# A change to a kernel

A Trainium2 kernel in raw Bass. Each change is traced through the code before it is run; then its result is given, and at the end why.

## The inputs

From the reference program:

~~~python
D_MODEL = 1024
BATCH = 1
SEQ = 256
DEPTH = 2
GRID_W = 64
CTX_LEN = 256
N_MIXERS = 2
N_A_LAYERS = (DEPTH + 1) // 2
N_B_LAYERS = DEPTH // 2
D_FF = 2816
N_MOD = 9
EPS = 1e-6
ROPE_BASE = 10000.0
Q_BLOCK = 128
NEG_INF = -1e30
A_HEADS = 8
A_HEAD_DIM = 64
A_V_DIM = 2 * A_HEAD_DIM
A_QKV_COLS = 3 * A_HEADS * A_V_DIM
A_WIDTH = A_HEADS * A_V_DIM
B_Q_HEADS = 16
B_KV_HEADS = 4
B_HEAD_DIM = 64
B_GROUP = B_Q_HEADS // B_KV_HEADS
B_QKV_COLS = (B_Q_HEADS + 2 * B_KV_HEADS) * B_HEAD_DIM
B_WIDTH = B_Q_HEADS * B_HEAD_DIM
WINDOW = 128
BAND_BLOCK = 128
HEAD_DIM = 64
NORM_EPS = 1e-6
RWKV_HEADS = 8
RWKV_WIDTH = RWKV_HEADS * HEAD_DIM
RWKV_DECAY_RANK = 64
RWKV_ICLR_RANK = 64
RWKV_GATE_RANK = 128
RWKV_GN_EPS = 64e-5
NSA_Q_HEADS = 8
NSA_KV_GROUPS = 2
NSA_CMP_LEN = 32
NSA_CMP_STRIDE = 16
NSA_CMP_HIDDEN = 256
NSA_SEL_BLOCK = 64
NSA_SEL_TOPN = 16
NSA_WINDOW = 512
NSA_FORCE_SCORE = 1e9
SWA_Q_HEADS = 8
SWA_KV_HEADS = 2
SWA_WINDOW = 128
REL_BUCKETS = 32
PEER_HEADS = 8
def setup_inputs(seed=0):
    out = dict(first_inputs(seed))
    for name, value in second_inputs(seed + 1).items():
        if name != "x":
            out[name + "_2"] = value
    return out
def setup_inputs(seed=0):
    import zlib
    import numpy as np
    out = dict(_drawn_inputs(seed))
    spreads = {}
    factors = {'b_q_gain': 6.371,
     'b_k_gain': 6.087,
     'b_sink': 8.0,
     'ln2_w_2': 3.203,
     'lnf_w_2': 2.844,
     'rwkv_k_k_2': 4.841,
     'rwkv_ln_w_2': 4.67,
     'rwkv_ln_b_2': 4.17,
     'nsa_pe_k_2': 7.796,
     'swa_sinks_2': 7.122}
    for name, (base, spread) in spreads.items():
        noise = np.random.default_rng([zlib.crc32(name.encode()), seed]).standard_normal(out[name].shape)
        drawn = base * np.exp(spread * noise) if base else spread * noise
        out[name] = __import__('jax').numpy.asarray(drawn.astype(out[name].dtype))
    for name, factor in factors.items():
        out[name] = (out[name] * factor).astype(out[name].dtype)
    return out
~~~

## The kernel

This version passes the check below. Parts that the changes do not touch are left out, as marked.

~~~python
import math
from contextlib import ExitStack
import numpy as np
import concourse.bass as bass
from concourse import mybir
P = 128
F32 = mybir.dt.float32
F32R = mybir.dt.float32r
U32 = mybir.dt.uint32
I32 = mybir.dt.int32
ALU = mybir.AluOpType
ACT = mybir.ActivationFunctionType
AX = mybir.AxisListType.X
D = 1024
DC = D // P
LAT, CTX = 256, 256
TOK = LAT + CTX
# ... lines 18 to 24 left out
A_HEADS = 8
# ... lines 26 to 30 left out
CH = 64
# ... lines 32 to 38 left out
W_TILE = 16
W_SLOTS = 3
GROUP = W_TILE // 2
SPLITS = 4
HALF = FC // 2
HALF_GROUPS = HALF * (2 * DC + DC) // GROUP
GATED_GROUPS = 2 * HALF * DC // GROUP
ABREAST = 4
assert GROUP == DC
# ... lines 48 to 54 stand in the diff
PARTNERS = [32 * b + 16 * a + i for a in range(2) for b in range(2) for i in range(16)]
B_COLS = [D, D + P, *range(0, D, P)]
B_ORDER = [8 * (c // 4) + 4 * x + c % 4 for c in range(8) for x in range(2)]
N_ORDER = [4 * x + u for u in range(4) for x in range(2)]
def by_head(order, a, axis, width=HD):
# ... lines 60 to 62 left out
def weight_plan():
    plan = []
    def add(name, layer, row, col, width=1):
        if len(plan) % W_TILE + width > W_TILE:
            while len(plan) % W_TILE:
                plan.append(None)
        plan.append((name, layer, row, col, width))
        plan.extend(["+"] * (width - 1))
    def align():
        while len(plan) % W_TILE:
            plan.append(None)
    def ffn(which, layer):
        align()
        for part in range(0, FC, HALF):
            if part == 0:
                columns = ABREAST_OF(which, layer)
                for k in range(DC):
                    for half, j in columns:
                        add(f"ffn_{which}_wi", layer, k * P, half * FF + j * P)
                    while len(plan) % GROUP:
# ... lines 83 to 86 left out
            for j in range(part or ABREAST, part + HALF):
# ... lines 88 to 90 left out
            for m in range(DC):
                for f in range(part, part + HALF):
# ... lines 93 to 103 left out
    for half in range(2):
# ... lines 105 to 117 left out
    square("b_w_o", 0, range(0, D, P), abreast=4)
    ffn("post", 1)
    align()
# ... lines 121 to 128 stand in the diff
        for name in ("nsa_ck", "nsa_cv"):
            for k in range(16):
                add(name + "_w1", l, k * P, 0, 2)
        square("nsa_ck_w2", l, [0], 2 * P)
        square("nsa_cv_w2", l, [0], 2 * P)
        for k in range(DC):
            add("w_in", l, k * P, IN["nvw"], 2)
        square("w_in", l, range(IN["sq"], IN["sv"], P))
        square("w_in", l, [IN["sv"]])
        square("w_in", l, range(IN["gates"], IN["gates"] + D, P))
        align()
        for m in range(DC):
            for i, name in enumerate(("w_br_a", "w_br_b", "w_br_c")):
                if i:
                    square("w_in", l, [IN["gates"] + i * D + m * P])
# ... lines 144 to 152 left out
    while len(plan) % W_TILE:
        plan.append(None)
    return plan
PLAN = weight_plan()
ASIDE = {PLAN.index((*first, width)) // W_TILE + i: at + i
         for l in range(2) for first, width, at, n in ((("nsa_ck_w1", l, 0, 0), 2, 0, 3), (("peer_wq", l, 0, 0), 1, 3, 6))
         for i in range(n)}
IN_RING = [n for n in range(len(PLAN) // W_TILE) if n not in ASIDE]
NTH = {n: i for i, n in enumerate(IN_RING)}
# ... lines 162 to 240 left out
class Signal:
    def __init__(self, sem, unit=1):
        self.sem, self.unit, self.seen = sem, unit, {}
    def due(self, eng, n=1):
        self.seen[id(eng)] = self.seen.get(id(eng), 0) + n
        return self.unit * self.seen[id(eng)]
class Ring:
    def __init__(self, full, free, bufs):
        self.full, self.free, self.bufs = full, free, bufs
        self.claimed, self.taken = 0, 0
    def given_back(self, n=1):
        return max(self.claimed + n - len(self.bufs), 0)
# ... lines 253 to 256 left out
    def claim(self):
        self.claimed += 1
        return self.bufs[(self.claimed - 1) % len(self.bufs)]
# ... lines 260 to 262 left out
def model_kernel(nc, wstream, adastream, adafirst, cond, cond_cols, vecs, consts, onehots, tokens, peer_uv, out):
    ctx = ExitStack()
    with ctx:
        def sem(name):
            return ctx.enter_context(nc.semaphore(name))
        def sb(name, shape, dt=F32):
            return ctx.enter_context(nc.sbuf_tensor(name, shape, dt))
        def signal(name, unit=1):
# ... lines 271 to 276 stand in the diff
        ada_t = sb("ada_t", [P, 2, D])
        cst = sb("cst", [P, N_CONST])
        vec = sb("vec", [P, N_VEC])
# ... lines 280 to 284 left out
        with ExitStack() as split:
            def part(name, *shape):
                return split.enter_context(nc.sbuf_tensor(name, [P, *shape], F32R))
            h_hi, h_lo = part("h_hi", DC, TOK), part("h_lo", DC, TOK)
            w_hi, w_lo = part("w_hi", SPLITS, GROUP * P), part("w_lo", SPLITS, GROUP * P)
            hid_hi, hid_lo = part("hid_hi", HALF, TOK), part("hid_lo", HALF, TOK)
        with ExitStack() as split:
            part("under_bias", 16 * 3 * P)
            merged_hi = part("merged_hi", DC, LAT)
            part("under_w", 2 * SPLITS * GROUP * P)
# ... lines 295 to 300 stand in the diff
            at, width = CONST_AT[name]
            w = w or width
            return cst[:, at + i * w:at + (i + 1) * w]
        def v(name, i=0, w=1):
            at = VEC_AT[name][0] + i
            return vec[:, at:at + w]
        ident, ones, bones = const("ident"), const("ones"), const("bones")
        eps = const("eps")
        class Carve:
            def __init__(self, at=0):
                self.at = at
            def __call__(self, *shape):
                n = int(np.prod(shape))
                a = arena[:, self.at:self.at + n]
# ... lines 315 to 329 left out
        w_full = [sem(f"w_full{i}") for i in range(W_SLOTS)]
        aside_full = [sem(f"aside_full{i}") for i in range(9)]
        aside = [arena[:, ARENA - (i + 1) * W_TILE * P:ARENA - i * W_TILE * P] for i in range(3)]
# ... lines 333 to 342 left out
        xn_ready = signal("xn_ready")
# ... lines 344 to 346 left out
        h_ready = signal("h_ready")
        hid_ready = signal("hid_ready")
        act_chain, dve_chain, pool_chain = sem("act_chain"), sem("dve_chain"), sem("pool_chain")
        D_ = ring("psd", [ps[:, i, :] for i in range(4)])
        A_ = ring("psa", [ps[:, 4 + i, :] for i in range(4)])
        phases = {}
        def end_phase(eng):
            n = phases[id(eng)] = phases.get(id(eng), 0) + 1
            eng.drain().then_inc(phase_done, 1)
            eng.wait_ge(phase_done, 4 * n)
        class Stepper:
# ... lines 358 to 365 left out
            def reached(self, n):
                self.eng.wait_ge(self.chain, n)
        IN_ROWS = (3, 4, 5)
        class Weights:
            def __init__(self, pe):
                self.pe, self.at, self.owed, self.tile, self.used = pe, 0, 0, None, 0
            def next(self, *key, width=1):
                while PLAN[self.at] in (None, "+"):
                    self.at += 1
                assert PLAN[self.at] == (*key, width), (PLAN[self.at], key, width)
                tile, b = divmod(self.at, W_TILE)
                if self.tile != tile:
                    self.wait_for(*key, width=width)
                    if self.tile is not None and self.tile not in ASIDE:
                        self.owed += 1
                    if ASIDE.get(self.tile) in IN_ROWS:
                        self.used += 1
                    self.tile = tile
                self.at += 1
                return self.standing(*key, width=width)
            def standing(self, *key, width=1):
                tile, b = divmod(PLAN.index((*key, width)), W_TILE)
                if tile in ASIDE:
                    return aside[ASIDE[tile]][:, b * P:(b + width) * P]
                return wt[:, NTH[tile] % W_SLOTS, b * P:(b + width) * P]
            def wait_for(self, *key, width=1):
                tile = PLAN.index((*key, width)) // W_TILE
                if tile in ASIDE:
                    self.pe.wait_ge(aside_full[ASIDE[tile]], 16 * (key[1] + 1))
                else:
                    self.pe.wait_ge(w_full[NTH[tile] % W_SLOTS], 16 * (NTH[tile] // W_SLOTS + 1))
            def go_to(self, *key, width=1):
                self.at = PLAN.index((*key, width))
            def go_on_behind(self, *key, owed, width=1):
                self.go_to(*key, width=width)
                self.tile, self.owed = self.at // W_TILE, owed
# ... lines 402 to 408 left out
            def mm(o, lhsT, rhs, start=True, stop=True, inc=None, **kw):
                ins = pe.matmul(o, lhsT, rhs, start=start, stop=stop, **kw)
                if inc is not None:
                    ins.then_inc(inc, 1)
                elif W.used and not start:
                    ins.then_inc(aside_used, 1)
                    W.used -= 1
                elif W.owed and not start:
                    ins.then_inc(w_free, 1)
                    W.owed -= 1
                return ins
            return mm
        def pe_project(pe, W, mm, name, l, cols, T, ring_of, src, parts_ready=False):
            for n, c in enumerate(cols):
                r = ring_of(n)
                pe.wait_ge(r.free, r.given_back())
# ... lines 425 to 431 stand in the diff
            pe.wait_ge(A_.free, A_.given_back())
            bank = A_.claim()
            for k in range(DC):
# ... lines 435 to 451 left out
        def dve_scaled(dve, step, k, T, l, which):
            for r in range(T // LAT):
                seg = slice(r * LAT, (r + 1) * LAT)
                step(dve.tensor_scalar(hT[:, k, seg], xT[:, k, seg], mod[:, l, (3 * which + 1) * DC + k, r:r + 1], None,
                                       ALU.mult))
        def pe_parts(pe, mm, T, idle=0, square=square_of, summed=SUMMED):
# ... lines 458 to 487 left out
        def dve_normed_chunk(dve, dst, k, seg, gain):
            return dve.scalar_tensor_tensor(out=dst, in0=xT[:, k, seg], scalar=gain, in1=rstd[:, seg],
                                            op0=ALU.mult, op1=ALU.mult)
# ... lines 491 to 497 stand in the diff
                ins = act.activation(seg, seg, ACT.Identity, bias=mod[:, l, 3 * which * DC + k, r:r + 1],
                                     scale=mod[:, l, (3 * which + 1) * DC + k, r:r + 1])
            return ins
        def dve_residual(dve, step, m, l, which, T, last, nxt=None, square=square_of, summed=SUMMED):
            dve.wait_ge(D_.full, D_.filled())
            bank = D_.take()
            for r in range(T // LAT):
                seg = xT[:, m, r * LAT:(r + 1) * LAT]
                ins = dve.scalar_tensor_tensor(out=seg, in0=bank[:, r * LAT:(r + 1) * LAT],
                                               scalar=mod[:, l, (3 * which + 2) * DC + m, r:r + 1], in1=seg,
# ... lines 508 to 519 left out
        SPLIT_END = 2 * DC * TOK + 2 * SPLITS * GROUP * P
# ... lines 521 to 532 left out
        h_hi_ready = signal("h_hi_ready")
        raw_ready = signal("raw_ready")
        def groups_of(name, layer, cols, col=0):
            first = PLAN.index((name, layer, 0, col, 1))
            assert first % W_TILE == 0
            return range(first // GROUP, first // GROUP + cols // P * DC // GROUP)
        def raw_group(g):
            return wt[:, NTH[g // 2] % W_SLOTS, (g % 2) * GROUP * P:(g % 2 + 1) * GROUP * P]
        class SplitHi:
# ... lines 542 to 545 left out
            def ahead(self):
                if self.left:
                    g = self.left.pop(0)
                    n = NTH[g // 2]
                    self.act.wait_ge(w_full[n % W_SLOTS], 16 * (n // W_SLOTS + 1))
                    self.act.wait_ge(split_ring.free, split_ring.given_back())
                    hi, _ = split_ring.claim()
                    self.act.activation(hi, raw_group(g), ACT.Copy).then_inc(w_hi_ready.sem, 1)
        split_done = [0]
        class SplitLo:
# ... lines 556 to 559 left out
            def ahead(self):
                if self.left:
                    g = self.left.pop(0)
                    self.dve.wait_ge(w_hi_ready.sem, w_hi_ready.due(self.dve))
                    hi, lo = split_ring.bufs[split_done[0] % SPLITS]
# ... lines 565 to 572 left out
        class SplitWeights:
            def __init__(self, pe, W):
                self.pe, self.W, self.group, self.owed = pe, W, None, 0
            def next(self, *key, width=1):
                W = self.W
                while PLAN[W.at] in (None, "+"):
                    W.at += 1
                assert PLAN[W.at] == (*key, width), (PLAN[W.at], key)
                group, b = divmod(W.at, GROUP)
                if self.group != group:
                    self.pe.wait_ge(split_ring.full, split_ring.filled())
                    self.bufs = split_ring.take()
                    if self.group is not None:
                        self.owed += 1
                    self.group = group
                W.at += 1
                return [w[:, b * P:(b + width) * P] for w in self.bufs]
            def mm(self, o, pairs, start, stop, inc):
                for i, (a, b) in enumerate(pairs):
                    ins = self.pe.matmul(o, a, b, start=start and i == 0, stop=stop and i == len(pairs) - 1)
                if inc is not None:
                    ins.then_inc(inc, 1)
                elif self.owed and not start:
                    ins.then_inc(split_ring.free, 1)
                    self.owed -= 1
# ... lines 598 to 607 left out
        def pe_by_chunk(pe, SW, columns, T, key, before=lambda k: None, amid=lambda k: None, behind=lambda k: None, early=lambda: None):
            def high(k, c, bank):
                hi, lo = SW.next(*key(k, c))
                SW.mm(bank[:, 0:T], ((hi, h_hi[:, k, 0:T]), (lo, h_hi[:, k, 0:T])), k == 0, False, None)
                return hi
            for k in range(DC - 1):
                before(k)
                pe.wait_ge(h_hi_ready.sem, h_hi_ready.due(pe))
# ... lines 616 to 620 left out
                pe.wait_ge(h_ready.sem, h_ready.due(pe))
# ... lines 622 to 626 left out
            pe.wait_ge(h_hi_ready.sem, h_hi_ready.due(pe))
            for i in range(0, len(columns), 2):
                ws = [high(k, c, bank) for c, _, bank in columns[i:i + 2]]
                if i == 0:
                    pe.wait_ge(h_ready.sem, h_ready.due(pe))
# ... lines 632 to 669 left out
        def dve_low(dve, k, T):
            dve.wait_ge(h_hi_ready.sem, h_hi_ready.due(dve))
            dve.tensor_tensor(h_lo[:, k, 0:T], hT[:, k, 0:T], h_hi[:, k, 0:T].bitcast(F32),
                              ALU.subtract).then_inc(h_ready.sem, 1)
        def dve_xn(dve, k, T):
            dve.tensor_tensor(hT[:, k, 0:T], xT[:, k, 0:T], rstd[:, 0:T], ALU.mult).then_inc(xn_ready.sem, 1)
# ... lines 676 to 739 left out
        def act_first_norm(act, step, groups, T):
# ... lines 741 to 743 left out
            def tokens(k):
                act.wait_ge(xn_ready.sem, xn_ready.due(act))
                act.wait_ge(mod_set, k + 1)
                step(modulate(act, 0, 0, T, k))
                act.activation(h_hi[:, k, 0:T], hT[:, k, 0:T], ACT.Copy).then_inc(h_hi_ready.sem, 1)
# ... lines 749 to 761 left out
        def act_split_norm(act, groups, l, sub, T, abreast=False):
            weights = SplitHi(act, groups, BEGUN, BEGUN)
            for k in range(DC):
                act.wait_ge(xn_ready.sem, xn_ready.due(act))
                for r in range(T // LAT):
                    seg = slice(r * LAT, (r + 1) * LAT)
                    ins = act.activation(h_hi[:, k, seg], hT[:, k, seg], ACT.Identity,
                                         bias=mod[:, l, 3 * sub * DC + k, r:r + 1])
                ins.then_inc(h_hi_ready.sem, 1)
# ... lines 771 to 773 left out
        def dve_split_norm(dve, step, groups, l, sub, T, abreast=False):
            weights = SplitLo(dve, step, groups, BEGUN, BEGUN)
            dve.wait_ge(rstd_ready.sem, rstd_ready.due(dve))
            for k in range(DC + 2):
                if k < DC:
                    if k == DC - 1:
                        dve_scaled(dve, step, k, T, l, sub)
                    dve.tensor_tensor(hT[:, k, 0:T], hT[:, k, 0:T], rstd[:, 0:T], ALU.mult).then_inc(xn_ready.sem, 1)
                if k >= 2:
                    j = k - 2
                    dve.wait_ge(h_hi_ready.sem, h_hi_ready.due(dve))
                    for r in range(T // LAT):
                        seg = slice(r * LAT, (r + 1) * LAT)
# ... lines 787 to 789 left out
                    ins.then_inc(h_ready.sem, 1)
# ... lines 791 to 799 left out
        def pe_ffn(pe, W, mm, which, l, T, idle=0, first=False):
            SW = SplitWeights(pe, W)
# ... lines 802 to 841 left out
        def act_ffn(act, step, which, l, sub, T, following, first=False):
# ... lines 843 to 854 left out
            def hidden(j):
                act.wait_ge(raw_ready.sem, raw_ready.due(act))
                act.activation(hid_hi[:, j, 0:T], hid_raw[:, 0:T], ACT.Copy).then_inc(hid_hi_ready.sem, 1)
# ... lines 858 to 876 left out
        def dve_ffn(dve, step, which, l, sub, T, following, ada=(), nxt=None, first=False):
# ... lines 878 to 881 left out
            def raw():
# ... lines 883 to 926 left out
        def pool_swapped(pool, n):
            for i in range(n):
                pool.wait_ge(qn_ready.sem, qn_ready.due(pool))
                qn, turned = qn_bufs[i % 2], swap_bufs[i % 2]
                for a in range(4):
                    src, dst = (slice(32 * b, 32 * b + 32) for b in (a, a ^ 1))
                    pool.dma_start(turned[dst, :], qn[src, :]).then_inc(swapped[i % 2].sem, 16)
        def act_squared(act, step, T):
# ... lines 935 to 938 left out
            raw, sq = raw_ring.claim(), sqh_ring.claim()
            act.activation(raw[:, 0:T], bank[:, 0:T], ACT.Copy).then_inc(raw_ring.full, 1)
# ... lines 941 to 952 left out
        def dve_normed(dve, step, i, out_, gain, T):
            dve.wait_ge(raw_ring.full, raw_ring.filled())
            dve.wait_ge(rs_ring.full, rs_ring.filled())
            raw, r, qn = raw_ring.take(), rs_ring.take(), qn_bufs[i % 2]
# ... lines 957 to 965 left out
        def dve_turned(dve, step, i, out_):
            dve.wait_ge(swapped[i % 2].sem, swapped[i % 2].due(dve))
            o, turned = out_[:, 0:LAT], swap_bufs[i % 2]
# ... lines 969 to 972 left out
        def pe_a_qkv(pe, W, mm):
            SW = SplitWeights(pe, W)
# ... lines 975 to 1060 left out
        A_UNITS = [(h, q) for q in range(4) for h in range(A_HEADS)]
        LAG = 3
        U = Carve()
        a_probs = [U(2, TOK) for _ in range(3)]
        a_mixed = [U(TOK) for _ in range(3)]
        turned = [U(4, P) for _ in range(4)]
# ... lines 1067 to 1077 left out
        SA, SB, SN = Attention("a"), Attention("b"), Attention("n")
        def keys_of(q):
            return (0, TOK) if q < QT else (LAT, TOK)
        def pe_a_attend(pe, W, mm):
            n = len(A_UNITS)
            for i in range(n + LAG + 1):
                if i < n:
                    h, q = A_UNITS[i]
                    k0, k1 = keys_of(q)
                    if i >= 2:
                        pe.wait_ge(SA.raised, i - 1)
# ... lines 1089 to 1093 left out
                if LAG <= i < n + LAG:
# ... lines 1095 to 1097 left out
                    pe.wait_ge(SA.even, u + 1)
                    for j in range((k1 - k0) // P):
                        ins = pe.transpose(t[:, j * P:(j + 1) * P], a[:, j * P:(j + 1) * P], ident)
                    ins.then_inc(SA.turned, 1)
                if i > LAG:
# ... lines 1103 to 1106 left out
                    pe.wait_ge(SA.kept, u + 1)
                    if u >= 2:
                        pe.wait_ge(SA.stored, u - 1)
# ... lines 1110 to 1115 left out
            pe.wait_ge(SA.stored, n)
# ... lines 1117 to 1128 left out
        def act_a_attend(act, step):
            n = len(A_UNITS)
            for i in range(n + LAG):
                if i >= LAG:
# ... lines 1133 to 1135 left out
                    act.wait_ge(SA.turned, u + 1)
                    act.activation(turned[u % 4][:, 0:w // P, :],
                                   turn_banks[u % 2][:, 0:w].rearrange("p (a b) -> p a b", b=P),
                                   ACT.Copy).then_inc(SA.kept, 1)
                if i < n:
                    k0, k1 = keys_of(A_UNITS[i][1])
                    w = k1 - k0
                    act.wait_ge(SA.peaked, i + 1)
# ... lines 1144 to 1146 left out
                    ins.then_inc(SA.raised, 1)
                if n <= i < n + 2:
                    h = i - n
                    act.wait_ge(SA.stored, A_UNITS.index((h, 3)) + 1)
                    act_head_square(act, step, h)
        def dve_a_attend(dve, step):
            n = len(A_UNITS)
            for i in range(n + LAG + 2):
                if i < n:
                    k0, k1 = keys_of(A_UNITS[i][1])
                    dve.wait_ge(SA.scored, i + 1)
                    dve.tensor_reduce(nmax[:, i % 8, :], a_banks[i % 2][:, :, 0:k1 - k0], AX, ALU.max,
                                      negate=True).then_inc(SA.peaked, 1)
                if 1 <= i < n + 1:
                    u = i - 1
                    rs = rsum[:, u % 8, :]
                    dve.wait_ge(SA.raised, u + 1)
                    dve.reciprocal(rs, rs).then_inc(a_inverse, 1)
                if i >= LAG + 2:
                    x = i - LAG - 2
                    h, q = A_UNITS[x]
                    dve.wait_ge(SA.valued, x + 1)
                    dve.tensor_copy(oT[:, h, q * P:(q + 1) * P], value_banks[x % 2][:, 0:P]).then_inc(SA.stored, 1)
                if 2 <= i < n + 2:
# ... lines 1171 to 1175 left out
                    dve.scalar_tensor_tensor(out=a[:, 0:w], in0=p[:, 0, 0:w], scalar=rs[:, 0:1], in1=p[:, 1, 0:w],
                                             op0=ALU.mult, op1=ALU.add).then_inc(SA.even, 1)
# ... lines 1178 to 1184 left out
        def pe_a_out(pe, W, mm):
            SW = SplitWeights(pe, W)
# ... lines 1187 to 1189 left out
        def act_a_out(act, step):
            weights = SplitHi(act, with_next(groups_of("a_w_o", 0, D), ffn_groups("post", 0)), ahead=1)
            for h in range(A_HEADS + 1):
# ... lines 1193 to 1202 left out
                if h >= 1:
                    act.wait_ge(raw_ready.sem, raw_ready.due(act))
                    act.activation(h_hi[:, h - 1, :], oT[:, h - 1, :], ACT.Copy).then_inc(h_hi_ready.sem, 1)
# ... lines 1206 to 1213 left out
        def dve_a_out(dve, step):
            weights = SplitLo(dve, step, with_next(groups_of("a_w_o", 0, D), ffn_groups("post", 0)), ahead=1)
            for h in range(A_HEADS + 1):
# ... lines 1217 to 1223 left out
                if h >= 1:
                    dve.wait_ge(h_hi_ready.sem, h_hi_ready.due(dve))
                    dve.tensor_tensor(h_lo[:, h - 1, :], oT[:, h - 1, :], h_hi[:, h - 1, :].bitcast(F32),
                                      ALU.subtract).then_inc(h_ready.sem, 1)
# ... lines 1228 to 1251 left out
        def pe_b_qkv(pe, W, mm):
            SW = SplitWeights(pe, W)
# ... lines 1254 to 1300 left out
        def pe_b_attend(pe, W, mm):
            n = len(B_PAIRS)
            for i in range(n + LAG + 1):
# ... lines 1304 to 1311 left out
                if LAG <= i < n + LAG:
# ... lines 1313 to 1321 left out
                    ins.then_inc(SB.turned, 1)
# ... lines 1323 to 1333 left out
        def act_b_attend(act):
            n = len(B_PAIRS)
            for i in range(n + LAG):
                if i >= LAG:
                    u = i - LAG
                    act.wait_ge(SB.turned, u + 1)
                    act.activation(b_turned[u % 3], ps[:, 4:6].rearrange("p x (a b) -> p x a b", b=P),
                                   ACT.Copy).then_inc(SB.kept, 1)
                if i < n:
                    sv = sinkv[:, i % 8]
                    act.wait_ge(SB.peaked, i + 1)
# ... lines 1345 to 1348 left out
        def dve_b_attend(dve, step):
            step(dve.tensor_scalar(sink_neg, v("b_sink", 0, B_HEADS), -1.0, None, ALU.mult))
            n = len(B_PAIRS)
            for i in range(n + LAG + 2):
                if i < n:
                    u, q = B_PAIRS[i]
                    sv, sink = sinkv[:, i % 8], sink_neg[:, 2 * u:2 * u + 2]
                    dve.wait_ge(SB.scored, i + 1)
# ... lines 1357 to 1361 left out
                if i >= LAG + 2:
                    x = i - LAG - 2
                    ux, qx = B_PAIRS[x]
                    dve.wait_ge(SB.valued, x + 1)
                    dve.tensor_copy(oB[:, ux, qx * P:(qx + 1) * P], value_banks[x % 2][:, 0:P]).then_inc(SB.stored, 1)
                if i < n:
                    step.reached(top)
                    step.reached(step.mark(dve.tensor_tensor(sv[:, 0, :], sv[:, 0, :], sink, ALU.min)))
                    dve.tensor_tensor(sv[:, 2, :], sv[:, 0, :], sink, ALU.subtract).then_inc(SB.peaked, 1)
# ... lines 1371 to 1380 left out
        def pool_b_attend(pool):
            for w in range(len(B_PAIRS)):
                pool.wait_ge(b_inverse, w + 1)
                if w >= 3:
                    pool.wait_ge(SB.turned, w - 2)
# ... lines 1386 to 1388 left out
        B0 = 16 * 3 * P
# ... lines 1390 to 1421 left out
            bank = D_.take()
            dve.tensor_copy(dst, bank[:, 0:w]).then_inc(D_.free, 1)
        def slot(n, k=1):
# ... lines 1425 to 1431 stand in the diff
        pprev, iclr, gate, kk, bonus, sqk, kmod = fm(8), fm(9), fm(10), fm(11), fm(12), fm(13), fm(14)
        rt, kt, at_, bt = pcum, pinv, pprev, iclr
        vtok, atok, btok, ktok = (slot(n).rearrange("p (t f) -> p t f", t=2) for n in (15, 11, 0, 1))
# ... lines 1435 to 1441 left out
        ROWS = [slice(i * CH, (i + 1) * CH) for i in range(2)]
# ... lines 1443 to 1454 left out
        to_act = signal("to_act")
        to_dve = signal("to_dve")
        def by_group(tok, t):
# ... lines 1458 to 1464 stand in the diff
                        pe.wait_ge(A_.free, A_.given_back())
                        mm(A_.claim()[:, 0:LAT], w[r, m * P:(m + 1) * P], zs[r, z, :]).then_inc(A_.full, 1)
# ... lines 1467 to 1476 stand in the diff
            for m in range(RC):
                pe.wait_ge(A_.free, A_.given_back())
                mm(A_.claim()[:, 0:LAT], bones, sqk[:, m]).then_inc(A_.full, 1)
            for n in (3, 8, 9, 10, 11):
                project(n)
# ... lines 1482 to 1487 left out
            pe.wait_ge(A_.free, A_.claimed)
            nsa_bank[l, 0] = A_.bufs[(A_.claimed + 3) % 4]
# ... lines 1490 to 1512 stand in the diff
            for m in range(RC):
                act.wait_ge(A_.full, A_.filled())
                bank = A_.take()
# ... lines 1516 to 1531 stand in the diff
                    step(dve.tensor_copy(raw[:, 1:], bank[:, 0:LAT]))
                    dve.sem_inc(D_.free, 1)
                    z = zs[:, n, :]
# ... lines 1535 to 1540 stand in the diff
            for m in range(RC):
                step(dve.tensor_scalar(kk[:, m], zk[:, m], v("k_k", l * RC + m), None, ALU.mult))
            step(dve.tensor_tensor(sqk, kk, kk, ALU.mult))
# ... lines 1544 to 1549 left out
            step(dve.tensor_tensor(pprev, lcum, ld, ALU.subtract))
# ... lines 1551 to 1580 left out
        class NsaColumns:
# ... lines 1582 to 1596 left out
            def project(self, steps):
                for _ in range(steps):
                    if self.done % DC == 0:
                        self.pe.wait_ge(N_.free, N_.given_back())
                        self.bank = N_.claim()
                    self.step(self.bank)
# ... lines 1603 to 1609 left out
        def pe_rwkv_core(pe, W, mm, l):
# ... lines 1611 to 1653 left out
            def first(t):
# ... lines 1655 to 1723 left out
        def act_rwkv_core(act, step, l):
            def tokens(dst):
                for t in range(2):
                    act.wait_ge(A_.full, A_.filled())
                    bank = A_.take()
                    act.activation(dst[:, t], bank, ACT.Copy).then_inc(A_.free, 1)
# ... lines 1730 to 1743 left out
            def nsa_query(n):
                act.wait_ge(N_.full, l * len(NSA_COLS) + n + 1)
                act.activation(fN[:, n, :], nsa_bank[l, n][:, 0:LAT], ACT.Copy, scale=SCALE).then_inc(N_.free, 1)
# ... lines 1747 to 1770 left out
            for t in range(2):
                for c in range(2):
                    act.wait_ge(A_.full, A_.filled())
                    bank = A_.take()
                    act.activation(xat[:, :, t, c * CH:(c + 1) * CH],
                                   bank[:, 0:4 * CH].rearrange("p (u j) -> p u j", j=CH), ACT.Copy).then_inc(A_.free, 1)
# ... lines 1777 to 1841 left out
        def pe_rwkv_out(pe, W, mm, l):
            project = nsa_columns[l].project
# ... lines 1844 to 2041 left out
        def act_nsa_in(act, step, l):
# ... lines 2043 to 2058 left out
            for t in range(2):
                act.wait_ge(K_.full, K_.filled())
                act.activation(vsw[:, t, 0, :], K_.take()[:, 0:P], ACT.Copy).then_inc(K_.free, 1)
# ... lines 2062 to 2178 left out
        def pe_rel(pe, W, mm, l):
# ... lines 2180 to 2184 left out
            place = [0, None]
# ... lines 2186 to 2350 left out
        def pe_merge(pe, W, mm, l):
            SW = SplitWeights(pe, W)
# ... lines 2353 to 2382 left out
            for m in range(2, DC):
                if m == DC - 1:
                    pe.wait_ge(A_.free, A_.given_back())
                    first = A_.claim()
# ... lines 2387 to 2438 left out
        def act_merge(act, step, l):
# ... lines 2440 to 2444 left out
            for n in range(N_MERGE + 1):
# ... lines 2446 to 2457 left out
                if n and n % 3 == 0:
                    m = n // 3 - 1
                    act.wait_ge(raw_ready.sem, raw_ready.due(act))
                    act.activation(merged_hi[:, m], merged[:, m], ACT.Copy).then_inc(h_hi_ready.sem, 1)
            def scaled(k, seg):
                act.wait_ge(res_ready.sem, res_ready.due(act))
                act.activation(hT[:, k, seg], xT[:, k, seg], ACT.Copy,
                               scale=v("ln2", l * DC + k)).then_inc(h_ready.sem, 1)
# ... lines 2466 to 2495 left out
        def dve_merge(dve, step, l):
            weights = SplitLo(dve, step, merge_groups(l), ahead=1)
            for n, (whole, hi, lo) in enumerate(TO_SPLIT):
                dve.wait_ge(h_hi_ready.sem, h_hi_ready.due(dve))
                ins = dve.tensor_tensor(lo, whole, hi.bitcast(F32), ALU.subtract)
                if whole is TO_SPLIT[-1][0]:
                    step(ins)
                    dve.sem_inc(h_ready.sem, 1)
                else:
                    ins.then_inc(h_ready.sem, 1)
                for _ in range(GROUPS_BEHIND.get(n, 0)):
                    weights.ahead()
            for n in range(N_MERGE + 1):
# ... lines 2509 to 2511 left out
                if n and n % 3 == 0:
                    m = n // 3 - 1
                    dve.wait_ge(h_hi_ready.sem, h_hi_ready.due(dve))
                    dve.tensor_tensor(merged_lo[:, m], merged[:, m], merged_hi[:, m].bitcast(F32),
                                      ALU.subtract).then_inc(h_ready.sem, 1)
# ... lines 2517 to 2619 left out
        def act_peer_squares(act, t):
            for half in range(2):
                seg = slice(4 * half, 4 * half + 4), slice(t * P, (t + 1) * P)
                act.wait_ge(res_ready.sem, res_ready.due(act))
                act.activation(hT[:, seg[0], seg[1]], xT[:, seg[0], seg[1]], ACT.Square).then_inc(part_ready.sem, 1)
        def act_peer_root(act, step, t):
            seg = slice(t * P, (t + 1) * P)
# ... lines 2627 to 2629 left out
        def dve_first_tile(dve, l, k):
            seg = slice(0, P)
# ... lines 2632 to 2635 left out
            else:
                dve_normed_chunk(dve, ztok[:, 0, k * P:(k + 1) * P], k, seg, v("lnf", k)).then_inc(first_out, 1)
        def dve_last_norm(dve):
            seg = slice(P, LAT)
# ... lines 2640 to 2713 left out
        def act_peer(act, step, l):
# ... lines 2715 to 2730 left out
            for i, (t, h) in enumerate(HEADS):
# ... lines 2732 to 2737 left out
                for s in range(h * PEER_K, (h + 1) * PEER_K):
# ... lines 2739 to 2746 left out
                    act.activation(diag[n % DIAGS], ident, ACT.Copy, scale=a[:, 1:2]).then_inc(diag_ready.sem, 1)
# ... lines 2748 to 2795 left out
        def dve_numbers(dve, step, t, h, first, n, width, known=0):
# ... lines 2797 to 2852 left out
        def dve_peer_out(dve, step, t, done, l=None):
            for half, bank in enumerate(y_banks(t)):
# ... lines 2855 to 2858 left out
                seg = xT[:, 4 * half:4 * half + 4, t * P:(t + 1) * P]
# ... lines 2860 to 2897 left out
        def _(pe):
            W = Weights(pe)
            mm = make_mm(pe, W)
            def b_out():
                pe_bias(pe, mm)
                SW = SplitWeights(pe, W)
# ... lines 2904 to 2940 left out
        def _(act):
            step = Stepper(act, act_chain)
            def b_out():
                weights = SplitHi(act, with_next(groups_of("b_w_o", 0, D), ffn_groups("post", 1)), ahead=1)
                for k in range(DC):
                    act.activation(h_hi[:, k, 0:LAT], oB[:, k, :], ACT.Copy).then_inc(h_hi_ready.sem, 1)
# ... lines 2947 to 2989 left out
        def _(dve):
            step = Stepper(dve, dve_chain)
            def b_out():
                dve_bias(dve, step)
                weights = SplitLo(dve, step, with_next(groups_of("b_w_o", 0, D), ffn_groups("post", 1)), ahead=1)
                for k in range(DC):
                    dve.wait_ge(h_hi_ready.sem, h_hi_ready.due(dve))
                    dve.tensor_tensor(h_lo[:, k, 0:LAT], oB[:, k, :], h_hi[:, k, 0:LAT].bitcast(F32),
                                      ALU.subtract).then_inc(h_ready.sem, 1)
# ... lines 2999 to 3032 left out
        def _(pool):
# ... lines 3034 to 3036 left out
            for n in range(N_STAGES):
# ... lines 3038 to 3048 left out
                    pool_store_bias(pool)
                if n == 9:
                    pool_copy_bias(pool)
# ... lines 3052 to 3057 stand in the diff
                    pool_ada(pool, ADA_POST0)
                if n == 5:
                    pool_ada(pool, ADA_PRE1)
# ... lines 3061 to 3066 left out
        def _(sp):
            sp.dma_start(cst[:, 0:N_FIRST], consts[:, 0:N_FIRST]).then_inc(ones_loaded, 16)
            sp.dma_start(mini[:, 4 * P:6 * P], cond_cols).then_inc(cols_loaded, 16)
            for i in range(2):
                half = slice(i * DC // 2, (i + 1) * DC // 2)
                sp.dma_start(xT[:, half, :], tokens[:, half, :]).then_inc(tok_loaded[i], 16)
            sp.dma_start(vec[:, :], vecs).then_inc(vec_loaded, 16)
            merge_at = [NTH[PLAN.index(("w_br_a", l, 0, 0, 1)) // W_TILE] for l in range(2)]
            out_at = [NTH[PLAN.index(("w_out", l, 0, 0, 1)) // W_TILE] for l in range(2)]
            layer_at = PLAN.index(("peer_subkeys", 0, 0, (2 * PEER_H - 1) * P, 1)) // W_TILE + 1
            for n in range(W_TILES):
                for i in STRIPS_BEFORE.get(n, ()):
# ... lines 3079 to 3083 left out
                if n == W_SLOTS:
# ... lines 3085 to 3087 left out
                for l in range(2):
                    if NTH[n] == NTH[PLAN.index(("w_in", l, 0, IN["nq"], 1)) // W_TILE] + W_SLOTS:
# ... lines 3090 to 3097 left out
                if NTH[n] >= W_SLOTS:
                    sp.wait_ge(w_free, NTH[n] - W_SLOTS + 1)
                slot = NTH[n] % W_SLOTS
                sp.dma_start(wt[:, slot, :], wstream[n]).then_inc(w_full[slot], 16)
# ... lines 3102 to 3115 left out
def pack(inputs):
# ... lines 3117 to 3154 left out
    w_in = arrays["w_in"].copy()
    for at, width in ((IN["nq"], HD), (IN["ngate"], 3), (IN["sq"], HD)):
# ... lines 3157 to 3176 left out
    first = by_row[:, :, :2].transpose(3, 1, 0, 2, 4).reshape(DC, P, DC * 2 * P)
# ... lines 3178 to 3201 left out
~~~

## The check

Each version is built for the chip and then run in the instruction-level simulator with its race detector on. The run must end, and the outputs must be finite and agree with the reference within bounds. A version can fail by a data race, a semaphore race, a deadlock, NaN or inf, wrong values, a read of memory that it has not written, or a refusal by the build. The simulator fills memory that was never written with NaN and refuses most reads of bytes that still belong to an earlier tile.

## Change 1, to the kernel above

~~~diff
--- before.py
+++ after.py
@@ -48,7 +48,9 @@
 IN = dict(rw=0, nq=1792, nkc=2304, nvc=2432, nks=2560, nvs=2688, nkw=2816, nvw=2944, ngate=3072,
           sq=3096, sk=3608, sv=3736, gates=3864)
 MIX_ORDER = (12, 13, 4, 5, 6, 7, 0, 1, 2, 3, 8, 9, 10, 11)
-AFTER_MIX = {6: "rwkv_wa", 0: "rwkv_g2"}
+AFTER_MIX = {7: ("rwkv_wa", "rwkv_g2")}
+PLAIN_MIX = 2
+DVE_LOWS = ()
 def ABREAST_OF(which, layer):
     columns = [(half, j) for j in range(ABREAST) for half in range(2)]
     return columns[:-1] if (which, layer) == ("pre", 0) else columns
@@ -121,8 +123,8 @@
     for l in range(2):
         for n in MIX_ORDER:
             square("w_in", l, [n * P])
-            if n in AFTER_MIX:
-                add(AFTER_MIX[n], l, 0, 0, 4)
+            for name in AFTER_MIX.get(n, ()):
+                add(name, l, 0, 0, 4)
         square("w_in", l, [*range(IN["nq"], IN["nvs"], P), IN["nkw"]])
         square("w_in", l, [IN["nvs"]])
         align()
@@ -271,6 +273,9 @@
             return Signal(sem(name), unit)
         def ring(name, bufs):
             return Ring(sem(name + "_full"), sem(name + "_free"), bufs)
+        with ExitStack() as split:
+            x_rounded, h_rounded = (split.enter_context(nc.sbuf_tensor(name, [P, DC, TOK], F32R))
+                                    for name in ("x_rounded", "h_rounded"))
         xT = sb("xT", [P, DC, TOK])
         hT = sb("hT", [P, DC, TOK])
         wt = sb("wt", [P, W_SLOTS, W_TILE * P])
@@ -295,6 +300,9 @@
             z_hi, z_lo = part("z_hi", DC, LAT), part("z_lo", DC, LAT)
             o_hi, o_lo = part("o_hi", 3 * RC, LAT), part("o_lo", 3 * RC, LAT)
             merged_lo = part("merged_lo", DC, LAT)
+        with ExitStack() as split:
+            part("under_in", 16 * 3 * P + 16 * 1024)
+            in_w = part("in_w", 3, 2, GROUP * P)
         arena = sb("arena", [P, ARENA])
         ps = ctx.enter_context(nc.psum_tensor("ps", [P, 8, 512], F32))
         def const(name, i=0, w=None):
@@ -425,7 +433,7 @@
                 bank = r.claim()
                 for k in range(DC):
                     if parts_ready and n == 0:
-                        pe.wait_ge(h_ready.sem, h_ready.due(pe))
+                        pe.wait_ge(xn_ready.sem, (DENSE_NORMS + l) * DC + k + 1)
                     mm(bank[:, 0:T], W.next(name, l, k * P, c), src[:, k, 0:T], k == 0, k == DC - 1,
                        r.full if k == DC - 1 else None)
         def pe_norm(pe, mm, T):
@@ -491,7 +499,7 @@
         def dve_norm(dve, seg, gain, first):
             dve.wait_ge(rstd_ready.sem, rstd_ready.due(dve))
             for k in range(DC):
-                dve_normed_chunk(dve, hT[:, k, seg], k, seg, v(gain, first + k)).then_inc(h_ready.sem, 1)
+                dve_normed_chunk(dve, hT[:, k, seg], k, seg, v(gain, first + k)).then_inc(xn_ready.sem, 1)
         def modulate(act, l, which, T, k):
             for r in range(T // LAT):
                 seg = hT[:, k, r * LAT:(r + 1) * LAT]
@@ -1425,7 +1433,33 @@
             return arena[:, B0 + n * 1024:B0 + (n + k) * 1024]
         def fm(n):
             return slot(n).rearrange("p (m t) -> p m t", t=LAT)
-        zraw = arena[:, B0 + 15 * 1024:B0 + 15 * 1024 + 4 * (LAT + 1)].rearrange("p (m t) -> p m t", t=LAT + 1)
+        zraw = arena[:, B0 + 15 * 1024:B0 + 15 * 1024 + 2 * (LAT + 1)].rearrange("p (m t) -> p m t", t=LAT + 1)
+        n_hi, n_lo = x_rounded[:, :, LAT:TOK], h_rounded[:, :, LAT:TOK]
+        in_bufs = [[in_w[:, i, half] for half in range(2)] for i in range(3)]
+        in_raised, in_free, in_split = SA.peaked, SA.turned, (SA.valued, SA.scored)
+        in_from = len(A_UNITS)
+        SPLIT_MIX = MIX_ORDER[PLAIN_MIX:]
+        DENSE_NORMS = 6
+        def in_count(l, j):
+            return l * len(SPLIT_MIX) + j
+        def in_lows(l, j, by_dve):
+            return in_from + sum((i in DVE_LOWS) == by_dve for i in range(len(SPLIT_MIX))) * l + sum(
+                (i in DVE_LOWS) == by_dve for i in range(j + 1))
+        def in_raw(l, j):
+            return raw_group(PLAN.index(("w_in", l, 0, SPLIT_MIX[j] * P, 1)) // GROUP)
+        def act_in_high(act, l, *js):
+            for j in js:
+                n = in_count(l, j)
+                tile = NTH[PLAN.index(("w_in", l, 0, SPLIT_MIX[j] * P, 1)) // W_TILE]
+                act.wait_ge(w_full[tile % W_SLOTS], 16 * (tile // W_SLOTS + 1))
+                if n >= 3:
+                    act.wait_ge(in_free, in_from + n - 2)
+                act.activation(in_bufs[n % 3][0], in_raw(l, j), ACT.Copy).then_inc(in_raised, 1)
+        def low_part(eng, l, j):
+            n = in_count(l, j)
+            hi, lo = in_bufs[n % 3]
+            eng.wait_ge(in_raised, in_from + n + 1)
+            eng.tensor_tensor(lo, in_raw(l, j), hi.bitcast(F32), ALU.subtract).then_inc(in_split[j in DVE_LOWS], 1)
         zs = arena[:, B0 + 4096:B0 + 4096 + 14 * LAT].rearrange("p (m t) -> p m t", t=LAT)
         zr, zk, zv = zs[:, 0:4], zs[:, 4:8], zs[:, 8:12]
         ld, lcum, pcum, pinv = fm(0), fm(1), fm(2), fm(3)
@@ -1458,7 +1492,26 @@
             return tok[:, t].rearrange("p (u g f) -> p u g f", g=2, f=HD)
         def pe_rwkv_in(pe, W, mm, l):
             def project(n):
-                pe_project(pe, W, mm, "w_in", l, [n * P], LAT, lambda _: D_, hT, parts_ready=n == MIX_ORDER[0])
+                if n not in SPLIT_MIX:
+                    pe_project(pe, W, mm, "w_in", l, [n * P], LAT, lambda _: D_, hT, parts_ready=n == MIX_ORDER[0])
+                    return
+                j = SPLIT_MIX.index(n)
+                c = in_count(l, j)
+                if j == 0:
+                    h_hi_ready.due(pe, 2)
+                    pe.wait_ge(h_ready.sem, h_ready.due(pe, 2))
+                pe.wait_ge(in_split[j in DVE_LOWS], in_lows(l, j, j in DVE_LOWS))
+                pe.wait_ge(D_.free, D_.given_back())
+                bank = D_.claim()
+                hi, lo = in_bufs[c % 3]
+                for k in range(DC):
+                    W.next("w_in", l, k * P, n * P)
+                    f = slice(k * P, (k + 1) * P)
+                    pe.matmul(bank[:, 0:LAT], hi[:, f], n_hi[:, k], start=k == 0, stop=False)
+                    ins = pe.matmul(bank[:, 0:LAT], hi[:, f], n_lo[:, k], start=False, stop=False)
+                    if k == 0 and c:
+                        ins.then_inc(in_free, 1)
+                    mm(bank[:, 0:LAT], lo[:, f], n_hi[:, k], False, k == DC - 1, D_.full if k == DC - 1 else None)
             def lora(w, z, parts):
                 for m in range(RC):
                     for r in parts:
@@ -1467,10 +1520,13 @@
             for n in (12, 13, 4, 5, 6):
                 project(n)
             pe.wait_ge(act_ready.sem, act_ready.due(pe))
-            lora(W.next("rwkv_wa", l, 0, 0, width=4), 12, ROWS)
-            for n in (7, 0):
-                project(n)
-            lora(W.next("rwkv_g2", l, 0, 0, width=4), 13, [slice(0, P)])
+            W.wait_for("rwkv_wa", l, 0, 0, width=4)
+            lora(W.standing("rwkv_wa", l, 0, 0, width=4), 12, ROWS)
+            project(7)
+            W.next("rwkv_wa", l, 0, 0, width=4)
+            gates_up = W.next("rwkv_g2", l, 0, 0, width=4)
+            project(0)
+            lora(gates_up, 13, [slice(0, P)])
             for n in (1, 2):
                 project(n)
             pe.wait_ge(mix_ready.sem, mix_ready.due(pe))
@@ -1490,23 +1546,32 @@
             nsa_columns[l] = NsaColumns(pe, W, mm, l)
             nsa_columns[l].early(DC)
         def act_rwkv_in(act, step, l):
+            for half in range(2):
+                act.wait_ge(xn_ready.sem, xn_ready.due(act, DC // 2))
+                ks = slice(half * DC // 2, (half + 1) * DC // 2)
+                act.activation(n_hi[:, ks], hT[:, ks, 0:LAT], ACT.Copy).then_inc(h_hi_ready.sem, 1)
+            act_in_high(act, l, 0, 1, 2)
             act.wait_ge(to_act.sem, to_act.due(act))
             step(act.activation(zs[0:64, 12, :], zs[0:64, 12, :], ACT.Tanh))
             step(act.activation(zs[:, 13, :], zs[:, 13, :], ACT.Sigmoid))
             act.sem_inc(act_ready.sem, 1)
+            act_in_high(act, l, 3, 4)
             for m in range(RC):
                 for dst, bias in ((ld, "w0"), (iclr, "a0")):
                     act.wait_ge(A_.full, A_.filled())
                     bank = A_.take()
                     act.activation(dst[:, m], bank[:, 0:LAT], ACT.Sigmoid, bias=v(bias, l * RC + m)).then_inc(A_.free, 1)
+            act_in_high(act, l, 5, 6, 7)
             for m in range(RC):
                 act.wait_ge(A_.full, A_.filled())
                 bank = A_.take()
                 act.activation(gate[:, m], bank[:, 0:LAT], ACT.Copy).then_inc(A_.free, 1)
             act.drain().then_inc(to_dve.sem, 1)
             load_ln_exp(act)
+            act_in_high(act, l, 8)
             act.wait_ge(to_act.sem, to_act.due(act))
             act.activation(pprev, pprev, ACT.Exp)
+            act_in_high(act, l, 9)
             act.activation(pcum, lcum, ACT.Exp)
             step(act.activation(pinv, lcum, ACT.Exp, scale=-1.0))
             act.sem_inc(to_dve.sem, 1)
@@ -1516,16 +1581,20 @@
                 step(act.activation(lcum[:, m], bank[:, 0:LAT], ACT.Copy))
                 act.sem_inc(A_.free, 1)
             act.sem_inc(to_dve.sem, 1)
+            act_in_high(act, l, 10, 11)
             act.wait_ge(to_act.sem, to_act.due(act))
             act_rsqrt(act, step, lcum, lcum, 1.0, 0.0)
             act.sem_inc(to_dve.sem, 1)
+        def pool_rwkv_in(pool, l):
+            for j in [j for j in range(len(SPLIT_MIX)) if j not in DVE_LOWS]:
+                low_part(pool, l, j)
         def dve_rwkv_in(dve, step, l):
             dve_norm(dve, slice(P if l else 0, LAT), "ln1", l * DC)
             step(dve.memset(zraw[:, :, 0:1], 0.0))
             place = [0]
             def mix(*cols):
                 for n in cols:
-                    raw = zraw[:, place[0] % 4]
+                    raw = zraw[:, place[0] % 2]
                     place[0] += 1
                     dve.wait_ge(D_.full, D_.filled())
                     bank = D_.take()
@@ -1535,6 +1604,11 @@
                     step(dve.tensor_tensor(z, raw[:, 0:LAT], raw[:, 1:], ALU.subtract))
                     step(dve.scalar_tensor_tensor(out=z, in0=z, scalar=v("mu", l * 14 + n), in1=raw[:, 1:],
                                                   op0=ALU.mult, op1=ALU.add))
+            for half in range(2):
+                ks = slice(half * DC // 2, (half + 1) * DC // 2)
+                dve.wait_ge(h_hi_ready.sem, h_hi_ready.due(dve))
+                dve.tensor_tensor(n_lo[:, ks], hT[:, ks, 0:LAT], n_hi[:, ks].bitcast(F32), ALU.subtract
+                                  ).then_inc(h_ready.sem, 1)
             mix(12, 13)
             dve.sem_inc(to_act.sem, 1)
             mix(4, 5, 6, 7)
@@ -3052,6 +3126,7 @@
                 for l in range(2):
                     if n == 10 + l * 8:
                         pool_load_bias(pool, l)
+                        pool_rwkv_in(pool, l)
                 if n == 0:
                     pool_ada(pool, ADA_PRE0)
                 if n == 4:
~~~

### Trace

1. Hunks in order.
- Plan: `AFTER_MIX = {7: ("rwkv_wa", "rwkv_g2")}` moves both low-rank blocks behind column 7. `PLAIN_MIX = 2`, `DVE_LOWS = ()`.
- `x_rounded`, `h_rounded` (F32R) are allocated and released just before `xT`, `hT`.
- `in_w` [P, 3, 2, 1024] F32R lies under the arena, after 16*3*128 + 16*1024 = 22528 words.
- `pe_project` waits on `xn_ready`; `dve_norm` increments it instead of `h_ready`.
- `zraw` shrinks from 4 rows to 2. New helpers reuse `SA.peaked`, `SA.turned`, `SA.valued`.
- `pe_rwkv_in` does 12 of 14 columns as three split matmuls. ACT makes the high parts, Pool the low parts, and DVE makes `n_lo`.
- Pool calls `pool_rwkv_in` at stages 10 and 18.

2. Plan arithmetic. Is every split column one aligned group of 8? `align()` precedes the layer loop. The order becomes 12,13 | 4,5 | 6,7 | wa+g2 (8 blocks),0 | 1,2 | 3,8 | 9,10 | 11,nq. Each column starts at a multiple of 8, so `PLAN.index(...) // GROUP` is exact for layer 0. Layer 1 starts aligned if the left-out peer part ends on a tile; `layer_at = ... // W_TILE + 1` agrees with that. With both inserts 4 wide and adjacent, the old half-group offset disappears.

3. Weight order on PE. `lora` for wa runs before column 7, from relative tile 3, while `W` stands in tile 2. Can tile 3 arrive? It needs tile 0 released. `project(4)` moves to tile 1, and its low matmul at k=0 (`start` False, inc None) passes through `mm` and pays `w_free`. So yes, and `W.wait_for` guards the read. After column 7, `W.next("rwkv_wa")` and `W.next("rwkv_g2")` match the plan, then column 0. `gates_up` is used after `project(0)`; tile 3 is released only in `project(1)`. Closed.

4. Norm counts. Which value should PE wait for? Each of the six modulated norms (two layers, three each) gives 8 increments through `dve_xn` or `dve_split_norm`, so 48 = `DENSE_NORMS * DC`. Layer 0 waits 49..56, layer 1 57..64, matching 8 from `dve_norm` per layer. ACT's own count is 48 before, then 52 and 56 by `due(act, DC // 2)`. `h_ready` now gains 2 per layer and PE takes 2; `h_hi_ready` gains 2, DVE takes 2, and PE steps its counter by `h_hi_ready.due(pe, 2)`. The counters remain level.

5. `n_hi` and `n_lo`. These are the context halves of `xT` and `hT`. DVE reads `hT` written by its own `dve_norm`; the Trainium skill's VectorE page warns that a same-engine read after write is unsafe without a semaphore. Here DVE first waits on `h_hi_ready`, which ACT raised after waiting on `xn_ready` for those four chunks, so the chain returns through ACT. PE waits on `h_ready` after both halves. Context tokens are not used by the printed code after the B attention inputs; no printed line uses those halves as scratch.

6. The `in_w` ring. ACT at n=3 waits `SA.turned` ≥ 32+3-2 = 33. `SA.turned` ended at 32 in attention, and PE adds one at c=1, after the matmuls of c=0 in program order; the TensorE page says matmuls complete in that order. Middle: n=7 waits 37, raised at c=5. Last: n=23 waits 53, raised at c=21, which frees c=20, the same buffer (20%3 = 23%3 = 2). Pool waits `SA.peaked` ≥ 33+n, so its write to `lo` follows ACT's wait. PE waits `SA.valued` ≥ 32+12l+j+1; Pool gives exactly one per j. The old increments came from DVE (`peaked`) and PE (`valued`), all waited for long before by ACT and DVE, so no wait can be met by a stray one.

7. Raw tile lifetime. ACT waits `w_full`; Pool follows ACT; PE reaches the next tile only after its own `in_split` wait, and Pool runs in j order. So `w_free` cannot be paid while ACT or Pool still reads. Closed by `pe.wait_ge(in_split[...], in_lows(...))`.

8. Deadlock on ACT. Highs 0..2 need tiles 1 and 2; tile 2 needs the previous phase's last tile, released for layer 1 in `project(12)`, which waits only for `xn_ready`. Highs 3,4 need c=1, c=2, both before PE's lora, and tile 3. Highs 5,6,7 need c=3, c=4, c=5. c=5 is `project(1)`, behind `lora(gates_up)`: that claims A banks 9..12 and needs 8 given back, which ACT has just done. High 8 needs c=6 (`project(2)`). High 9 needs c=7 (`project(3)`), D claim 10, six banks returned: 12,13,4,5,6,7, all mixed before `kk`. Its A claims by `bones` need the four gate copies, done.

9. Highs 10,11 stand before ACT's last `to_act` wait. They need c=8 and c=9, D claims 11 and 12, so columns 0 and 1 must be mixed by then. Does DVE mix them before it waits for the root from ACT? The lines after `sqk` are left out, so the order cannot be checked. No printed line forces the bad order.

10. `in_w` against the prefetch area. `aside[0..2]` are the last 6144 words of the arena. The merge splits end at 6144+2048+8192+4096+6144+2048 = 28672, and `in_w` spans 22528..28672. If `ARENA` is 28672 they coincide, with aside 0 on buffer 2, which column 11 uses (11%3 = 2). SP's trigger is the tile of `nq` plus `W_SLOTS`. A wait for the `nq` tile's release would put the load behind column 11; without it, only tile 6 is known free, and column 11 may still be reading. Those SP lines are left out. The `+ W_SLOTS` lines up with `sp.wait_ge(w_free, NTH[n] - W_SLOTS + 1)`, exactly the release of the `nq` tile. This is open, not a finding.

11. Earlier owners of `in_w`: `hid_lo` ends near 27648, read by PE in stage 9. ACT writes only after `xn_ready`, which follows the last residual, hence those matmuls. Closed.

12. `zraw` with two rows: each `mix` operation goes through `step`, so a row is reused only after the previous reads. The memset covers both rows' first column. In words, 2*257 = 514 within slot 15.

13. Legality. Pool's subtract reads and writes SBUF only, which fits the rule that GPSIMD has no PSUM access. Both inputs start at partition 0. The matmuls pair F32R with F32R, 256 columns in one bank, `start` only at the first of 24 and `stop` at the last. The sum hi·hi + hi·lo + lo·hi keeps accuracy.

14. Pool's place: stage 4 is post 0 and stage 5 pre 1 by the `pool_ada` calls, so stage 10 is the first mixer input and 18 the second. Pool enters after `pool_load_bias`.

15. Weighing. Ring counts, norm counts and tile releases all close. The riskiest access is PE's read of buffer 2 for column 11 beside the aside load, first a possible data race; then the D bank order, a possible deadlock. Buffer reuse itself is closed by `act.wait_ge(in_free, in_from + n - 2)`. No printed line shows a fault, so a pass is forecast with moderate confidence.

Verdict before the run: it passes the check (chance of passing: 66 in 100).

### Result

The version passed the check. It also gave the right result on a Trainium2 chip.

## Why change 1 passed

A near version deadlocked:

~~~text
DeadlockException: Deadlock detected!
simulate(): machine quiescent with 14 timeline(s) still parked — deadlock:
  Core 0: PE waits for SP, SP waits for PE.
  Core 0: PE is stuck at I-9705 (EventSemaphore, just before kernel.py:418): w_full0 (Sem115) is 864 and must be >= 880. SP I-43164 (DMACopy, kernel.py:3177) would add 16, but SP is stuck at it; 27 more instructions would add to it.
  Core 0: SP is stuck at I-43164 (DMACopy, kernel.py:3177): w_free (Sem128) is 159 and must be >= 160. PE I-9986 (Matmult, kernel.py:418) would add 1, but comes 249 inst
~~~

From that version to this one:

~~~diff
--- before.py
+++ after.py
@@ -1512,6 +1512,5 @@
                     if k == 0 and c:
                         ins.then_inc(in_free, 1)
-                    ins = pe.matmul(bank[:, 0:LAT], lo[:, f], n_hi[:, k], start=False, stop=k == DC - 1)
-                ins.then_inc(D_.full, 1)
+                    mm(bank[:, 0:LAT], lo[:, f], n_hi[:, k], False, k == DC - 1, D_.full if k == DC - 1 else None)
             def lora(w, z, parts):
                 for m in range(RC):
~~~

The easiest place to break was weight-tile release. `W.next` only records a debt, `self.owed += 1`. In the printed lines the debt is paid only inside `mm`, on a matmul with `start` false and no `inc`, by `ins.then_inc(w_free, 1)`. In `project`, the two `hi` matmuls call `pe.matmul` directly and pay nothing. The line that pays is `mm(bank[:, 0:LAT], lo[:, f], n_hi[:, k], False, k == DC - 1, ...)`, whose first seven calls per column carry no `inc`. This rule comes from the code.

The near version issued that low matmul through `pe.matmul` too, so no split column paid. Its message fits. `w_full0` must reach 880 = 16 * 55, so the tile is number 162 in the ring. SP loads it only once `w_free` >= 162 - 3 + 1 = 160, and it is 159, so tile 159 is unreleased.

The message does not name the weights. Likely this is layer 0's `W.wait_for("rwkv_wa", ...)`: that tile is three behind the one holding columns 12 and 13, which is owed when `project(4)` moves on. The low-rank matmuls cannot pay, since each keeps the default `start=True`. The payer named, I-9986, comes later on PE.

The trace in hindsight. Step 3 decided it: it names the low matmul through `mm` as the payment that lets tile 3 arrive, which is what the near version lacks.

Step 8 is false in "waits only for `xn_ready`": `project(12)` also waits on `D_.free` and, through `W.next`, on `w_full`. Its conclusion stands.

The pass shows that neither open doubt, the D bank order of step 9 or the aside load of step 10, fails in the simulator. The chip run gave the right result, which alone does not prove an order. Step 2 rested on left-out peer lines for layer 1's alignment, and step 14 inferred stage numbers from the `pool_ada` names.

To carry over. When matmuls are moved from a wrapper to direct `pe.matmul` calls, check which of the remaining wrapped calls still meets the wrapper's conditions for releasing weight tiles, and that it comes before the wait for the tile reusing that slot.
